# A change to a kernel

A Trainium2 kernel in Tile for eight cores. Each change is traced through the code before it is run; then its result is given, and at the end why.

## The inputs

From the reference program:

~~~python
D_MODEL = 1024
BATCH = 1
SEQ = 2048
DEPTH = 1
GRID_W = 64
CTX_LEN = 256
MLA_HEADS = 8
MLA_Q_RANK = 256
MLA_KV_RANK = 256
MLA_NOPE = 64
MLA_ROPE = 32
MLA_V = 64
MLA_SCALE = (MLA_NOPE + MLA_ROPE) ** -0.5
Q_BLOCK = 128
RET_HEADS = 4
RET_DK = 128
RET_DV = 128
RET_CHUNK = 128
D_FF = 2816
CONV_WIDTH = 3
ROPE_BASE = 10000.0
EPS = 1e-6
MLA_WIDTH = MLA_HEADS * MLA_V
RET_WIDTH = RET_HEADS * RET_DV
MIX_WIDTH = MLA_WIDTH + RET_WIDTH
IN_SIZES = (MLA_Q_RANK, MLA_KV_RANK, MLA_ROPE, RET_HEADS * RET_DK, RET_HEADS * RET_DK, RET_WIDTH, RET_WIDTH)
IN_SPLITS = tuple(int(v) for v in np.cumsum(IN_SIZES)[:-1])
IN_COLS = int(sum(IN_SIZES))
kernel_name = 'hybrid_mla_retention_dit_block'
_drawn_inputs = setup_float32
def setup_float32(seed: int = 0) -> dict:
    key = jax.random.key(0)
    ks = jax.random.split(key, 21)
    nrm = lambda k, shape, scale: jax.random.normal(k, shape, jnp.float32) * scale
    h = jnp.arange(RET_HEADS, dtype=jnp.float32)
    decay_init = jnp.log(-jnp.log(1.0 - 2.0 ** (-5.0 - h)))
    return {
        'x': nrm(ks[0], (BATCH, SEQ, D_MODEL), 1.0),
        'c': nrm(ks[1], (BATCH, D_MODEL), 1.0),
        'ctx': nrm(ks[2], (BATCH, CTX_LEN, D_MODEL), 1.0),
        'c_ctx': nrm(ks[3], (D_MODEL,), 1.0),
        'w_ada': nrm(ks[4], (DEPTH, D_MODEL, 6 * D_MODEL), 0.5 * D_MODEL ** -0.5),
        'b_ada': nrm(ks[5], (DEPTH, 6 * D_MODEL), 0.02),
        'g_norm1': 1.0 + nrm(ks[6], (DEPTH, D_MODEL), 0.02),
        'w_in': nrm(ks[7], (DEPTH, D_MODEL, IN_COLS), D_MODEL ** -0.5),
        'g_q': 1.0 + nrm(ks[8], (DEPTH, MLA_Q_RANK), 0.02),
        'w_uq': nrm(ks[9], (DEPTH, MLA_Q_RANK, MLA_HEADS * (MLA_NOPE + MLA_ROPE)), MLA_Q_RANK ** -0.5),
        'g_kv': 1.0 + nrm(ks[10], (DEPTH, MLA_KV_RANK), 0.02),
        'w_ukv': nrm(ks[11], (DEPTH, MLA_KV_RANK, MLA_HEADS * (MLA_NOPE + MLA_V)), MLA_KV_RANK ** -0.5),
        'ret_decay': decay_init[None, None, :] + nrm(ks[12], (DEPTH, 2, RET_HEADS), 0.05),
        'g_ret': 1.0 + nrm(ks[13], (DEPTH, RET_WIDTH), 0.02),
        'w_out': nrm(ks[14], (DEPTH, MIX_WIDTH, D_MODEL), MIX_WIDTH ** -0.5),
        'g_norm2': 1.0 + nrm(ks[15], (DEPTH, D_MODEL), 0.02),
        'w_up': nrm(ks[16], (DEPTH, D_MODEL, 2 * D_FF), D_MODEL ** -0.5),
        'conv_w': nrm(ks[17], (DEPTH, CONV_WIDTH, 2 * D_FF), CONV_WIDTH ** -0.5),
        'conv_b': nrm(ks[18], (DEPTH, 2 * D_FF), 0.02),
        'w_down': nrm(ks[19], (DEPTH, D_FF, D_MODEL), D_FF ** -0.5),
        'g_final': 1.0 + nrm(ks[20], (D_MODEL,), 0.02),
    }
def setup_float32(seed=0):
    import zlib
    import numpy as np
    out = dict(_drawn_inputs(seed))
    spreads = {}
    factors = {'ctx': 3.08,
     'c_ctx': 2.945,
     'g_norm1': 8.0,
     'g_q': 8.0,
     'w_uq': 3.984,
     'g_kv': 8.0,
     'g_ret': 8.0,
     'g_norm2': 8.0,
     'conv_b': 8.0,
     'g_final': 2.947}
    for name, (base, spread) in spreads.items():
        noise = np.random.default_rng([zlib.crc32(name.encode()), seed]).standard_normal(out[name].shape)
        drawn = base * np.exp(spread * noise) if base else spread * noise
        out[name] = __import__('jax').numpy.asarray(drawn.astype(out[name].dtype))
    for name, factor in factors.items():
        out[name] = (out[name] * factor).astype(out[name].dtype)
    return out
def setup_inputs():
    return {k: jnp.asarray(v).astype(jnp.bfloat16) for k, v in setup_float32(0).items()}
~~~

## The kernel

This version passes the check below. Parts that the changes do not touch are left out, as marked.

~~~python
import numpy as np
import ml_dtypes
import concourse.bass as bass
# ... lines 4 to 9 stand in the diff
ALU = mybir.AluOpType
AX = mybir.AxisListType
GROUPS = [list(range(8))]
EPS = 1e-6
MLA_SCALE = 96.0 ** -0.5
RET_SCALE = 128.0 ** -0.5
def input_shard_spec():
    ax = ("core_a", "core_b", "hbm")
    return {
# ... lines 19 to 50 left out
def kernel(tc, ins, outs):
    nc = tc.nc
    V, S, G, T, SY = nc.vector, nc.scalar, nc.gpsimd, nc.tensor, nc.sync
    pid = nc.partition_id()
# ... lines 55 to 61 left out
    with st:
        P = st.enter_context(tc.sbuf_pool(name="P", bufs=1))
        X = st.enter_context(tc.sbuf_pool(name="X", bufs=1))
        PS = st.enter_context(tc.psum_pool(name="PS", bufs=2))
# ... lines 66 to 71 left out
        def big(shape, dt=F32):
            return PS.tile(shape, dt, name="big", tag="big", bufs=2)
        def one(shape, dt=F32):
            return PS.tile(shape, dt, name="one", tag="one", bufs=2)
        w_in = xt([128, 8, 2592], BF, "w_in")
        w_ada1 = xt([128, 8, 256], BF, "w_ada1")
        w_ada2 = xt([128, 8, 512], BF, "w_ada2")
        hT = xt([128, 8, 256], BF, "hT")
        hcT = xt([128, 8, 256], BF, "hcT")
        xc = xt([128, 2, 1024], BF, "xc")
        w_uq = xt([128, 2, 768], BF, "w_uq")
        w_ukv = xt([128, 2, 8, 128], BF, "w_ukv")
        w_uo = xt([128, 2, 128], BF, "w_uo")
        w_cx = xt([128, 8, 192], BF, "w_cx")
        qk_s = xt([96, 8, 512], BF, "qk_s")
# ... lines 87 to 90 left out
        dtab = xt([128, 4, 384], BF, "dtab")
        xi = xt([128, 2, 4, 256], BF, "xi")
        rqk = xt([128, 2, 2, 512], BF, "rqk")
        rv = xt([128, 2, 512], BF, "rv")
        sg = xt([128, 2, 512], BF, "sg")
        kz = xt([128, 2, 2, 512], BF, "kz")
        Ssend = xt([128, 8, 2, 64], BF, "Ssend")
        Srecv = xt([128, 8, 2, 64], BF, "Srecv")
        Tst = xt([128, 8, 2, 64], F32, "Tst")
        Tsend = xt([128, 8, 2, 64], BF, "Tsend")
        Trecv = xt([128, 8, 2, 64], BF, "Trecv")
        assert xoff[0] <= 90112 + 39936, xoff
        late = {}
        def xo(shape, dt, name, offset):
            late[name] = X.tile(shape, dt, name=name, offset=offset)
            return late[name]
        ADA = 41472
        ident = P.tile([128, 128], BF, name="ident")
# ... lines 109 to 111 left out
        smB = P.tile([128, 128], BF, name="smB")
        smC = P.tile([128, 128], BF, name="smC")
        sT0 = P.tile([128, 16], F32, name="sT0")
        sTA = P.tile([128, 68], F32, name="sTA")
        sTB = P.tile([128, 88], F32, name="sTB")
        sTC = P.tile([128, 88], F32, name="sTC")
        gt1b = P.tile([128, 1024], BF, name="gt1b")
        gt2b = P.tile([128, 1024], BF, name="gt2b")
        gfb = P.tile([128, 1024], BF, name="gfb")
        modo1 = P.tile([128, 4], F32, name="modo1")
        moda1 = P.tile([128, 8, 4], F32, name="moda1")
        modo2 = P.tile([128, 4], F32, name="modo2")
        moda2 = P.tile([128, 8, 4], F32, name="moda2")
        mod2 = P.tile([128, 32], F32, name="mod2")
        SH = P.tile([128, 2, 8], F32, name="SH")
        AB = P.tile([128, 3, 8], F32, name="AB")
        gtb = P.tile([128, 16], BF, name="gtb")
        sil = P.tile([128, 16], F32, name="sil")
        silf = P.tile([128, 16], F32, name="silf")
        siluc = P.tile([128, 8, 2, 2], BF, name="siluc")
        neghalf = P.tile([128, 8], F32, name="neghalf")
        ones = P.tile([128, 1], BF, name="ones")
        lg = P.tile([128, 8], F32, name="lg")
        rdb = P.tile([128, 8], BF, name="rdb")
        grb = P.tile([128, 512], BF, name="grb")
# ... lines 137 to 139 left out
        QK = A2.tile([97, 8, 512], BF, name="QK")
        KTc = A2.tile([97, 256], BF, name="KTc")
        vs = A2.tile([128, 8, 2, 64], BF, name="vs")
        os_ = [A2.tile([128, 8, 64], BF, name="os%d" % t) for t in range(2)]
        or_ = [A2.tile([128, 8, 64], BF, name="or%d" % t) for t in range(2)]
        vr = A2.tile([128, 8, 2, 64], BF, name="vr")
        Vp = A2.tile([128, 18, 65], BF, name="Vp")
        oret = A2.tile([128, 2, 512], BF, name="oret")
        oT = A2.tile([128, 8, 256], BF, name="oT")
        def wt(shape, dt, tag, bufs=2):
            return A2.tile(shape, dt, name=tag, tag=tag, bufs=bufs)
# ... lines 151 to 153 left out
        S.activation(out=silf[:, 0:1], in_=neghalf[:, 0:1], func=ACT.Silu)
        S.dma_start(out=sm0[0:8, :], in_=ins["c"][0].rearrange("(a b) -> a b", b=128))
        S.dma_start(out=sm0[8:16, :], in_=ins["c_ctx"][:].rearrange("(a b) -> a b", b=128))
        wad = ins["w_ada"][0].rearrange("(k p) c -> p k c", p=128)
        SY.dma_start(out=x_sb[:], in_=ins["x"][0].rearrange("(t p) d -> p t d", p=128))
        SY.dma_start(out=w_ada1[:], in_=wad[:, :, bass.ds(256 * pid, 256)])
        win = ins["w_in"][0].rearrange("(k p) c -> p k c", p=128)
        SY.dma_start(out=w_in[:, :, 256:544], in_=win[:, :, 256:544])
        SY.dma_start(out=w_in[:, :, 0:256], in_=win[:, :, 0:256])
# ... lines 163 to 165 left out
        G.dma_start(out=smB[0:88, :], in_=cw[0:88])
        G.dma_start(out=smC[0:44, :], in_=cw[88:132])
        G.dma_start(out=smC[44:88, :], in_=ins["conv_b"][0].rearrange("(a b) -> a b", b=128))
        tp = one([128, 16], BF)
        T.transpose(tp[:], sm0[:], ident[0:16, 0:16])
        V.tensor_copy(out=sT0[:], in_=tp[:])
        S.activation(out=sil[:], in_=sT0[:], func=ACT.Silu)
        sv = sil[:].rearrange("p (v k) -> p k v", v=2)
        V.tensor_copy(out=siluc[:, :, 0, :], in_=sv)
        V.tensor_tensor(out=siluc[:, :, 1, :], in0=sv, in1=siluc[:, :, 0, :], op=ALU.subtract)
        pm = one([128, 2, 4])
        for j in range(2):
# ... lines 178 to 184 stand in the diff
        V.tensor_scalar(out=sTA[:, 8:16], in0=sTA[:, 8:16], scalar1=1.0, scalar2=None, op0=ALU.add)
        V.tensor_scalar(out=sTA[:, 32:40], in0=sTA[:, 32:40], scalar1=1.0, scalar2=None, op0=ALU.add)
        def rsqrt_cols(src, n, scale, tag, psum=False):
            r = wt([128, n], F32, tag + "r")
            t = wt([128, n], F32, tag + "m")
            V.tensor_scalar(out=t[:], in0=src, scalar1=scale, scalar2=EPS, op0=ALU.mult, op1=ALU.add)
            G.tensor_tensor(out=r[:], in0=t[:], in1=neghalf[:, 0:n], op=ALU.pow)
            return r
        def diag_T(src, tag):
            ss = wt([128, 2], F32, tag + "ss")
            for t in range(2):
                junk = wt([128, 1024], BF, "junk", 1)
                S.activation(out=junk[:], in_=src[:, t, :], func=ACT.Square, accum_out=ss[:, t:t + 1])
            r = rsqrt_cols(ss[:], 2, 1.0 / 1024, tag)
            rh = wt([128, 2], BF, tag + "h")
            rl = wt([128, 2], F32, tag + "l")
            V.tensor_copy(out=rh[:], in_=r[:])
            V.tensor_tensor(out=rl[:], in0=r[:], in1=rh[:], op=ALU.subtract)
            dg = wt([128, 2, 2, 128], BF, "dg", 1)
            for t in range(2):
                V.tensor_scalar(out=dg[:, t, 0, :], in0=ident[:], scalar1=r[:, t:t + 1], scalar2=None, op0=ALU.mult)
                V.tensor_scalar(out=dg[:, t, 1, :], in0=ident[:], scalar1=rl[:, t:t + 1], scalar2=None, op0=ALU.mult)
            halves = []
            for hf in range(2):
                ps = big([128, 4, 256])
                for k in range(4):
                    for t in range(2):
                        for e in range(2):
                            T.matmul(ps[:, k, t * 128:(t + 1) * 128], lhsT=src[:, t, (hf * 4 + k) * 128:(hf * 4 + k + 1) * 128], rhs=dg[:, t, e, :], start=(e == 0 and t == 0 and k % 2 == 0), stop=e == 1, skip_group_check=True)
                halves.append(ps)
            return halves
        def affine_T(halves, dst, a, b):
            for k in range(8):
                o = dst(k)
                i = halves[k // 4][:, k % 4, :]
                if k % 2 == 0:
                    S.activation(out=o, in_=i, func=ACT.Identity, scale=a(k), bias=b(k))
                else:
                    V.tensor_scalar(out=o, in0=i, scalar1=a(k), scalar2=b(k), op0=ALU.mult, op1=ALU.add)
# ... lines 224 to 230 left out
        V.tensor_copy(out=w_ukv[0:1, 0, 0, 0:1], in_=moda1[0:1, 0, 0:1])
        first = SY.dma_start(out=w_ukv[:], in_=ins["w_ukv"][0].rearrange("(k p) (h c) -> p k h c", p=128, c=128))
        with tc.issue_after(first.ins):
            SY.dma_start(out=ropem[:], in_=ropem_d[bass.ds(pid, 1)].rearrange("o p t f -> p (o t) f"))
            SY.dma_start(out=w_uq[:], in_=ins["w_uq"][0].rearrange("(k p) c -> p k c", p=128))
            SY.dma_start(out=w_in[:, :, 1056:1312], in_=win[:, :, 1056:1312])
            SY.dma_start(out=w_in[:, :, 1312:1568], in_=win[:, :, 1312:1568])
            SY.dma_start(out=rope[:], in_=rope_d[bass.ds(pid, 1)].rearrange("o p t f -> p (o t) f"))
            SY.dma_start(out=cst[:], in_=const_d[:])
            SY.dma_start(out=rdb[:], in_=ins["ret_decay"][0].rearrange("a b -> (a b)").partition_broadcast(128))
            for a in (1568, 1824):
                SY.dma_start(out=w_in[:, :, a:a + 256], in_=win[:, :, a:a + 256])
# ... lines 243 to 257 stand in the diff
            a = wt([128, n, f], dt, tag + "a", bufs)
            b = wt([128, n, f], dt, tag + "b", bufs)
            cb_ = cos.unsqueeze(1).to_broadcast([128, n, f])
            bv = b[:].rearrange("p n (g two w) -> p n g two w", g=g, two=2)
            xv = xin.rearrange("p n (g two w) -> p n g two w", g=g, two=2)
            sv_ = sin.rearrange("p (g two w) -> p g two w", g=g, two=2)
            def mul(o, i0, i1):
                if r is None:
                    V.tensor_tensor(out=o, in0=i0, in1=i1, op=ALU.mult)
# ... lines 267 to 283 left out
        def latents(i):
# ... lines 285 to 290 left out
            pss = PS.tile([128, 2], F32, name="pss", tag="m", bufs=1)
# ... lines 292 to 309 left out
        for t in range(2):
# ... lines 311 to 313 left out
                    T.matmul(pkv[:, 4 * n:4 * n + 4, :], lhsT=cT[:, 2 + k, t * 128:(t + 1) * 128], rhs=w_ukv[:, k, 4 * n:4 * n + 4, :], start=k == 0, stop=k == 1)
            S.activation(out=k_sb[:, t, :, 0:64], in_=pkv[:, :, 0:64], func=ACT.Identity, scale=rk_[:, t:t + 1])
            V.tensor_scalar(out=vs[:, :, t, :], in0=pkv[:, :, 64:128], scalar1=rk_[:, t:t + 1], scalar2=None, op0=ALU.mult)
            to_heads(k_sb, t, 256)
        for t in range(2):
            pq = big([128, 8, 128])
            for n in range(2):
                for k in range(2):
                    T.matmul(pq[:, 4 * n:4 * n + 4, 0:96], lhsT=cT[:, k, t * 128:(t + 1) * 128], rhs=w_uq[:, k, n * 384:(n + 1) * 384], start=k == 0, stop=k == 1)
# ... lines 323 to 330 stand in the diff
        V.tensor_scalar(out=lg[:], in0=lg[:], scalar1=-1.0, scalar2=None, op0=ALU.mult)
        zeta = wt([128, 2, 2, 4], F32, "zeta", 1)
        for dr in range(2):
            for t in range(2):
                c0 = 1280 + dr * 2 + t
                V.tensor_tensor(out=zeta[:, dr, t, :], in0=lg[:, dr * 4:dr * 4 + 4], in1=cst[:, c0:c0 + 1].to_broadcast([128, 4]), op=ALU.mult)
        S.activation(out=zeta[:], in_=zeta[:], func=ACT.Exp)
        zown = wt([128, 2, 2], F32, "zown", 1)
        gown = wt([128, 2], F32, "gown", 1)
        hown = pid // 2
        V.tensor_copy(out=zown[:].unsqueeze(3), in_=zeta[:, :, :, bass.ds(hown, 1)])
        V.tensor_copy(out=gown[:].unsqueeze(2), in_=lg[:].rearrange("p (d h) -> p d h", d=2)[:, :, bass.ds(hown, 1)])
        S.activation(out=gown[:], in_=gown[:], func=ACT.Exp, scale=256.0)
# ... lines 344 to 350 left out
        def proj(t, c0):
            pp = one([128, 512])
            for k in range(8):
                T.matmul(pp[:], lhsT=hT[:, k, t * 128:(t + 1) * 128], rhs=w_in[:, k, c0:c0 + 512], start=k == 0, stop=k == 7)
            return pp
        def rproj(qk, c0, cs):
            for t in range(2):
                pp = proj(t, c0)
                raw = wt([128, 512], BF, "raw")
                S.copy(out=raw[:], in_=pp[:])
                rope_apply(rqk[:, qk, t, :].rearrange("p (h d) -> p h d", h=4), raw[:].rearrange("p (h d) -> p h d", h=4),
                           rope[:, t, cs:cs + 128], rope[:, t, cs + 128:cs + 256], 4, 1, 64, "rr")
        rproj(1, 1056, 256)
        for t in range(2):
            pp = proj(t, 1568)
            S.copy(out=rv[:, t, :], in_=pp[:])
        for dr in range(2):
            for t in range(2):
                V.tensor_tensor(out=kz[:, dr, t, :].rearrange("p (h d) -> p h d", h=4), in0=rqk[:, 1, t, :].rearrange("p (h d) -> p h d", h=4),
                                in1=zeta[:, dr, t, :].unsqueeze(2).to_broadcast([128, 4, 128]), op=ALU.mult)
            pst = one([128, 512])
            for h in range(4):
# ... lines 373 to 516 stand in the diff
                lq = QK[0:96, 4 * (j % 2) + t, (j // 2) * 128:(j // 2) * 128 + 128]
                for c in range(2):
                    pb = big([128, 2, 512])
                    for n in range(2):
                        s0 = c * 4 + n * 2
                        T.matmul(pb[:, n, :], lhsT=lq, rhs=QK[0:96, s0:s0 + 2, 256:512], start=True, stop=True)
                    V.tensor_reduce(out=mx[:, t, c:c + 1], in_=pb[:], axis=AX.XY, op=ALU.max)
                pb = one([128, 512])
                T.matmul(pb[:, 0:256], lhsT=lq, rhs=KTc[0:96, :], start=True, stop=True)
                V.tensor_reduce(out=mx[:, t, 2:3], in_=pb[:, 0:256], axis=AX.X, op=ALU.max)
            nm = wt([128, 4], BF, "nm")
            V.tensor_reduce(out=nm[:], in_=mx[:], axis=AX.X, op=ALU.max, negate=True)
            pm = PS.tile([128, 512], F32, name="pmm", tag="m", bufs=1)
            for t in range(4):
                T.matmul(pm[:, t * 128:(t + 1) * 128], lhsT=nm[:, t:t + 1].to_broadcast([128, 128]), rhs=ident[:], start=True, stop=True)
            V.tensor_copy(out=QK[96:97, 4 * (j % 2):4 * (j % 2) + 4, (j // 2) * 128:(j // 2) * 128 + 128], in_=pm[96:97, :].rearrange("p (a b) -> p a b", a=4))
        def attend(j):
            po = PS.tile([128, 4, 65], F32, name="po", tag="o", bufs=1)
            rq = QK[0:97, 4 * (j % 2):4 * (j % 2) + 4, (j // 2) * 128:(j // 2) * 128 + 128]
            for kt in range(18):
                ps = one([128, 512])
                lk = QK[0:97, kt // 2, 256 + (kt % 2) * 128:384 + (kt % 2) * 128] if kt < 16 else KTc[0:97, (kt - 16) * 128:(kt - 15) * 128]
                T.matmul(ps[:], lhsT=lk, rhs=rq, start=True, stop=True)
# ... lines 540 to 556 stand in the diff
                T.transpose(pot[:, p, :], or_[t][:, 2 * p:2 * p + 2, :].rearrange("p a c -> p (a c)"), ident[:])
            V.tensor_copy(out=oT[:, 0:4, t * 128:(t + 1) * 128], in_=pot[:])
            pp = big([128, 2, 512])
            for n in range(2):
                T.matmul(pp[:, n, :], lhsT=ident[:], rhs=x_sb[:, t, n * 512:(n + 1) * 512], start=True, stop=False)
            for i, k in enumerate((4, 5, 6, 7, 0, 1, 2, 3)):
                for n in range(2):
                    T.matmul(pp[:, n, :], lhsT=oT[:, k, t * 128:(t + 1) * 128], rhs=w_o[:, k, n * 512:(n + 1) * 512], start=False, stop=i == 7)
            pf = pp[:].rearrange("p a b -> p (a b)")
# ... lines 566 to 579 stand in the diff
                    S.activation(out=o, in_=ps[:, k, :], func=ACT.Identity, scale=AB[:, 2, k:k + 1], bias=mod2[:, 8 + k:9 + k])
# ... lines 581 to 595 stand in the diff
        def w1(j):
            return sTB[:, 44 + j:45 + j]
        def w2(j):
# ... lines 599 to 605 stand in the diff
        A2s.close()
        B = st.enter_context(tc.sbuf_pool(name="B", bufs=2, reuse_waits="tile"))
        act = xo([128, 22, 256], BF, "act", 90112 + 28704)
        w_dn = B.tile([128, 22, 1024], BF, name="w_dn", bufs=1)
        wdn = ins["w_down"][0].rearrange("(k p) c -> p k c", p=128)
        V.tensor_copy(out=w_dn[0:1, 0, 0:1], in_=hal[0:1, 1, 0:1])
        first = SY.dma_start(out=w_dn[:, 0:2, :], in_=wdn[:, 0:2, :])
        with tc.issue_after(first.ins):
# ... lines 614 to 632 left out
        for j in range(22):
# ... lines 634 to 636 left out
            S.activation(out=sgm[:], in_=g[:], func=ACT.Silu)
            G.tensor_tensor(out=act[:, j, :], in0=a[:], in1=sgm[:], op=ALU.mult)
        gath = xo([128, 2, 8, 1024], BF, "gath", 0)
        oview = outs[0][0].rearrange("(r t p) d -> p t r d", t=2, p=128)
        for t in range(2):
            pd = big([128, 2, 512])
            for k in range(22):
                for n in range(2):
# ... lines 645 to 659 stand in the diff
~~~

## The check

Each version is built for the chip and then run in the instruction-level simulator with its race detector on. The run must end, and the outputs must be finite and agree with the reference within bounds. A version can fail by a data race, a semaphore race, a deadlock, NaN or inf, wrong values, a read of memory that it has not written, or a refusal by the build. The simulator fills memory that was never written with NaN and refuses most reads of bytes that still belong to an earlier tile. Tile gives a tile its slot at its first write; tiles of one tag take their slots in the order in which the code first writes them, while other ready work may be reordered; a deadlock over slots is found when the kernel is built.

## Change 1, to the kernel above

~~~diff
--- before.py
+++ after.py
@@ -4,6 +4,7 @@
 from concourse import mybir
 from concourse.masks import make_identity
 from concourse.kernels.custom_comms import mesh
+from concourse.libnrt import PhysicalAddress, get_dma_mask_from_physical, logical_to_physical_core_id
 BF = mybir.dt.bfloat16
 F32 = mybir.dt.float32
 ACT = mybir.ActivationFunctionType
@@ -178,7 +179,7 @@
             for k in range(8):
                 T.matmul(pm[:, j, :], lhsT=w_ada1[:, k, j * 128:(j + 1) * 128], rhs=siluc[:, k].rearrange("p h v -> p (h v)"), start=k == 0 and j == 0, stop=k == 7, skip_group_check=True)
         V.tensor_reduce(out=modo1[:].rearrange("p (j v) -> p j v", v=2), in_=pm[:].rearrange("p j (h v) -> p j v h", h=2), axis=AX.X, op=ALU.add)
-        mesh.tile_mesh_allgather_device(tc, moda1[:], modo1[:], "R p f -> S p R f", replica_groups=GROUPS)
+        mesh.tile_mesh_allgather_device(tc, moda1[:], modo1[:], "R p f -> S p R f", replica_groups=GROUPS, stream="x1")
         tp = one([128, 68], BF)
         T.transpose(tp[:], smA[0:68, :], ident[0:68, 0:68])
         V.tensor_copy(out=sTA[:], in_=tp[:])
@@ -243,15 +244,6 @@
             SY.dma_start(out=xc[:], in_=ins["ctx"][0].rearrange("(t p) d -> p t d", p=128))
             for a in (544, 800):
                 SY.dma_start(out=w_in[:, :, a:a + 256], in_=win[:, :, a:a + 256])
-            SY.dma_start(out=w_cx[:, :, 0:128], in_=win[:, :, bass.ds(1056 + 128 * (pid // 2), 128)])
-            SY.dma_start(out=w_cx[:, :, 128:192], in_=win[:, :, bass.ds(1568 + 64 * pid, 64)])
-            SY.dma_start(out=w_uo[:], in_=ins["w_ukv"][0].rearrange("(k p) c -> p k c", p=128)[:, :, bass.ds(128 * pid, 128)])
-            for a in (2080, 2336):
-                SY.dma_start(out=w_in[:, :, a:a + 256], in_=win[:, :, a:a + 256])
-            SY.dma_start(out=grb[:], in_=ins["g_ret"][0].partition_broadcast(128))
-            SY.dma_start(out=w_ada2[:, 0:4], in_=wad[:, 0:4, bass.ds(2048 + 512 * pid, 512)])
-            SY.dma_start(out=w_ada2[:, 4:8], in_=wad[:, 4:8, bass.ds(2048 + 512 * pid, 512)])
-            SY.dma_start(out=gfb[:], in_=ins["g_final"][:].partition_broadcast(128))
         def rope_apply(out, xin, cos, sin, n, g, w, tag, dt=BF, r=None):
             f = g * 2 * w
             bufs = 2 if n * f < 512 else 1
@@ -323,8 +315,16 @@
             S.activation(out=q_sb[:, t, :, 0:64], in_=pq[:, :, 0:64], func=ACT.Identity, scale=rq_[:, t:t + 1])
             rope_apply(q_sb[:, t, :, 64:96], pq[:, :, 64:96], ropem[:, t, 0:32], ropem[:, t, 32:64], 8, 2, 8, "qr", F32, rq_[:, t:t + 1])
             to_heads(q_sb, t, 0)
-        mesh.tile_mesh_alltoall_device(tc, QK[0:96], qk_s[:], replica_groups=GROUPS)
-        mesh.tile_mesh_alltoall_device(tc, vr[:].rearrange("p s t c -> p s (t c)"), vs[:].rearrange("p s t c -> p s (t c)"), replica_groups=GROUPS)
+        mesh.tile_mesh_alltoall_device(tc, QK[0:96], qk_s[:], replica_groups=GROUPS, stream="x2")
+        mesh.tile_mesh_alltoall_device(tc, vr[:].rearrange("p s t c -> p s (t c)"), vs[:].rearrange("p s t c -> p s (t c)"), replica_groups=GROUPS, stream="x3")
+        V.tensor_copy(out=w_in[0:1, 0, 2080:2081], in_=QK[0:1, 0, 0:1])
+        first = SY.dma_start(out=w_in[:, :, 2080:2336], in_=win[:, :, 2080:2336])
+        with tc.issue_after(first.ins):
+            SY.dma_start(out=w_in[:, :, 2336:2592], in_=win[:, :, 2336:2592])
+            SY.dma_start(out=grb[:], in_=ins["g_ret"][0].partition_broadcast(128))
+            SY.dma_start(out=w_ada2[:, 0:4], in_=wad[:, 0:4, bass.ds(2048 + 512 * pid, 512)])
+            SY.dma_start(out=w_ada2[:, 4:8], in_=wad[:, 4:8, bass.ds(2048 + 512 * pid, 512)])
+            SY.dma_start(out=gfb[:], in_=ins["g_final"][:].partition_broadcast(128))
         V.memset(QK[96:97, :, 256:512], 1.0)
         V.memset(KTc[96:97, :], 1.0)
         S.activation(out=lg[:], in_=rdb[:], func=ACT.Exp)
@@ -373,144 +373,7 @@
                 for t in range(2):
                     T.matmul(pst[:, h * 128:(h + 1) * 128], lhsT=kz[:, dr, t, h * 128:(h + 1) * 128], rhs=rv[:, t, h * 128:(h + 1) * 128], start=t == 0 and h == 0, stop=t == 1, skip_group_check=True)
             S.copy(out=Ssend[:, :, dr, :], in_=pst[:].rearrange("p (s c) -> p s c", c=64))
-        mesh.tile_mesh_alltoall_device(tc, Srecv[:].rearrange("p s d c -> p s (d c)"), Ssend[:].rearrange("p s d c -> p s (d c)"), replica_groups=GROUPS)
-        xch = diag_T(xc, "nx")
-        affine_T(xch, lambda k: hcT[:, k, :], lambda k: AB[:, 1, k:k + 1], lambda k: SH[:, 1, k:k + 1])
-        cTc = wt([128, 2, 256], BF, "cTc", 1)
-        sqc = wt([128, 2, 256], BF, "sqc", 1)
-        kc_sb = wt([128, 2, 96], BF, "kc_sb", 1)
-        vc = wt([128, 2, 64], BF, "vc", 1)
-        kcz = wt([128, 2, 2, 128], BF, "kcz", 1)
-        pcc = one([128, 2, 256])
-        for j in range(2):
-            for k in range(8):
-                T.matmul(pcc[:, j, :], lhsT=w_in[:, k, 256 + j * 128:384 + j * 128], rhs=hcT[:, k, :], start=k == 0 and j == 0, stop=k == 7, skip_group_check=True)
-            S.activation(out=sqc[:, j, :], in_=pcc[:, j, :], func=ACT.Square)
-            V.tensor_scalar(out=cTc[:, j, :], in0=pcc[:, j, :], scalar1=sTA[:, 66 + j:67 + j], scalar2=None, op0=ALU.mult)
-        pss = PS.tile([128, 2], F32, name="pss", tag="m", bufs=1)
-        for t in range(2):
-            for j in range(2):
-                T.matmul(pss[:, t:t + 1], lhsT=sqc[:, j, t * 128:(t + 1) * 128], rhs=ones[:], start=j == 0 and t == 0, stop=j == 1, skip_group_check=True)
-        rc_ = rsqrt_cols(pss[:], 2, 1.0 / 256, "cc", True)
-        pb = one([128, 2, 256])
-        for t in range(2):
-            for k in range(8):
-                T.matmul(pb[:, t, 0:32], lhsT=hcT[:, k, t * 128:(t + 1) * 128], rhs=w_in[:, k, 512:544], start=k == 0 and t == 0, stop=k == 7, skip_group_check=True)
-            for k in range(8):
-                T.matmul(pb[:, t, 32:224], lhsT=hcT[:, k, t * 128:(t + 1) * 128], rhs=w_cx[:, k, :], start=False, stop=k == 7, skip_group_check=True)
-        V.tensor_copy(out=kc_sb[:, :, 64:96], in_=pb[:, :, 0:32])
-        S.copy(out=vc[:], in_=pb[:, :, 160:224])
-        for dr in range(2):
-            for t in range(2):
-                V.tensor_scalar(out=kcz[:, dr, t, :], in0=pb[:, t, 32:160], scalar1=zown[:, dr, t:t + 1], scalar2=None, op0=ALU.mult)
-        pv = one([128, 2, 128])
-        for t in range(2):
-            for k in range(2):
-                T.matmul(pv[:, t, :], lhsT=cTc[:, k, t * 128:(t + 1) * 128], rhs=w_uo[:, k, :], start=k == 0 and t == 0, stop=k == 1, skip_group_check=True)
-            S.activation(out=kc_sb[:, t, 0:64], in_=pv[:, t, 0:64], func=ACT.Identity, scale=rc_[:, t:t + 1])
-            V.tensor_scalar(out=Vp[:, 16 + t, 0:64], in0=pv[:, t, 64:128], scalar1=rc_[:, t:t + 1], scalar2=None, op0=ALU.mult)
-        pkt = one([128, 2, 128], BF)
-        for t in range(2):
-            T.transpose(pkt[0:96, t, :], kc_sb[:, t, :], ident[:])
-        V.tensor_copy(out=KTc[0:96, :].rearrange("p (t c) -> p t c", t=2), in_=pkt[0:96])
-        V.memset(Vp[:, :, 64:65], 1.0)
-        V.tensor_copy(out=Vp[:, 0:16, 0:64], in_=vr[:].rearrange("p r t c -> p (r t) c"))
-        pst = PS.tile([128, 2, 64], F32, name="pst", tag="m", bufs=1)
-        for dr in range(2):
-            for t in range(2):
-                T.matmul(pst[:, dr, :], lhsT=kcz[:, dr, t, :], rhs=vc[:, t, :], start=t == 0 and dr == 0, stop=t == 1, skip_group_check=True)
-        V.tensor_copy(out=Tst[:, 0, 0, :], in_=pst[:, 0, :])
-        V.tensor_copy(out=Tst[:, 7, 1, :], in_=pst[:, 1, :])
-        for c in range(7):
-            V.scalar_tensor_tensor(out=Tst[:, c + 1, 0, :], in0=Tst[:, c, 0, :], scalar=gown[:, 0:1], in1=Srecv[:, c, 0, :], op0=ALU.mult, op1=ALU.add)
-            V.scalar_tensor_tensor(out=Tst[:, 6 - c, 1, :], in0=Tst[:, 7 - c, 1, :], scalar=gown[:, 1:2], in1=Srecv[:, 7 - c, 1, :], op0=ALU.mult, op1=ALU.add)
-        S.copy(out=Tsend[:], in_=Tst[:])
-        mesh.tile_mesh_alltoall_device(tc, Trecv[:].rearrange("p s d c -> p s (d c)"), Tsend[:].rearrange("p s d c -> p s (d c)"), replica_groups=GROUPS)
-        pm = PS.tile([128, 4, 2], F32, name="pm2", tag="m", bufs=1)
-        for j in range(4):
-            for k in range(8):
-                T.matmul(pm[:, j, :], lhsT=w_ada2[:, k, j * 128:(j + 1) * 128], rhs=siluc[:, k, :, 0], start=k == 0 and j == 0, stop=k == 7, skip_group_check=True)
-        V.tensor_reduce(out=modo2[:], in_=pm[:], axis=AX.X, op=ALU.add)
-        mesh.tile_mesh_allgather_device(tc, moda2[:], modo2[:], "R p f -> S p R f", replica_groups=GROUPS)
-        V.tensor_tensor(out=mod2[:], in0=moda2[:].rearrange("p r j -> p (r j)"), in1=sTA[:, 16:48], op=ALU.add)
-        V.tensor_tensor(out=AB[:, 2, :], in0=mod2[:, 16:24], in1=sTA[:, 56:64], op=ALU.mult)
-        V.tensor_copy(out=gtb[:, 0:8], in_=mod2[:, 0:8])
-        V.tensor_copy(out=gtb[:, 8:16], in_=mod2[:, 24:32])
-        rproj(0, 544, 0)
-        for t in range(2):
-            pp = proj(t, 2080)
-            sgt = wt([128, 512], BF, "raw")
-            S.activation(out=sgt[:], in_=pp[:], func=ACT.Silu)
-            V.tensor_tensor(out=sg[:, t, :], in0=sgt[:], in1=grb[:], op=ALU.mult)
-        qkT = xo([128, 8, 256], BF, "qkT", ADA)
-        qx = xo([128, 2, 4, 256], BF, "qx", ADA + 4096)
-        attd = xo([128, 4, 2, 256], BF, "attd", ADA + 8192)
-        for t in range(2):
-            ptr = one([128, 8, 128], BF)
-            for qk in range(2):
-                for h in range(4):
-                    T.transpose(ptr[:, qk * 4 + h, :], rqk[:, qk, t, h * 128:(h + 1) * 128], ident[:])
-            S.copy(out=qkT[:, :, t * 128:(t + 1) * 128], in_=ptr[:])
-        for dr in range(2):
-            V.tensor_tensor(out=qx[:, dr], in0=qkT[:, 0:4, :], in1=xi[:, dr], op=ALU.mult)
-        for h in range(4):
-            pat = one([128, 2, 256])
-            for k in range(2):
-                T.matmul(pat[:, k, :], lhsT=qkT[:, 4 + h, k * 128:(k + 1) * 128], rhs=qkT[:, h, :], start=True, stop=True)
-            for k in range(2):
-                V.tensor_tensor(out=attd[:, h, k, :], in0=pat[:, k, :], in1=dtab[:, h, (1 - k) * 128:(3 - k) * 128], op=ALU.mult)
-        for t in range(2):
-            py = one([128, 4, 128])
-            for h in range(4):
-                for k in range(2):
-                    T.matmul(py[:, h, :], lhsT=attd[:, h, k, t * 128:(t + 1) * 128], rhs=rv[:, k, h * 128:(h + 1) * 128], start=k == 0 and h == 0, stop=False, skip_group_check=True)
-                for dr in range(2):
-                    T.matmul(py[:, h, :], lhsT=qx[:, dr, h, t * 128:(t + 1) * 128], rhs=Trecv[:, 2 * h:2 * h + 2, dr, :], start=False, stop=dr == 1, skip_group_check=True)
-            bst = wt([128, 4, 6], F32, "bst")
-            mv = wt([128, 4, 2], F32, "mv")
-            for h in range(4):
-                V.bn_stats(out=bst[:, h, :], in_=py[:, h, :])
-                V.bn_aggr(out=mv[:, h, :], in_=bst[:, h, :])
-            r = rsqrt_cols(mv[:, :, 1], 4, 1.0, "gn")
-            nb = wt([128, 4], F32, "nb")
-            V.scalar_tensor_tensor(out=nb[:], in0=mv[:, :, 0], scalar=-1.0, in1=r[:], op0=ALU.mult, op1=ALU.mult)
-            yn = wt([128, 4, 128], BF, "yn")
-            for h in range(4):
-                S.activation(out=yn[:, h, :], in_=py[:, h, :], func=ACT.Identity, scale=r[:, h:h + 1], bias=nb[:, h:h + 1])
-            V.tensor_tensor(out=oret[:, t, :], in0=yn[:].rearrange("p h d -> p (h d)"), in1=sg[:, t, :], op=ALU.mult)
-            pot = one([128, 4, 128], BF)
-            for h in range(4):
-                T.transpose(pot[:, h, :], oret[:, t, h * 128:(h + 1) * 128], ident[:])
-            V.tensor_copy(out=oT[:, 4:8, t * 128:(t + 1) * 128], in_=pot[:])
-        w_o = xo([128, 8, 1024], BF, "w_o", 90112)
-        wup = ins["w_up"][0].rearrange("(k p) c -> p k c", p=128)
-        w_up = [None] * 22
-        order = []
-        for i in range(22):
-            j = (i // 2) + 11 * (i % 2)
-            w_up[j] = xo([128, 8, 256], BF, "w_up%d" % j, i * 4096)
-            order.append(j)
-        V.tensor_copy(out=w_up[0][0:1, 0, 0:1], in_=Trecv[0:1, 0, 0, 0:1])
-        first = SY.dma_start(out=w_up[0][:], in_=wup[:, :, 0:256])
-        wov = ins["w_out"][0].rearrange("(k p) c -> p k c", p=128)
-        with tc.issue_after(first.ins):
-            for i, j in enumerate(order):
-                if i == 12:
-                    for q in range(4):
-                        SY.dma_start(out=w_o[:, 2 * q:2 * q + 2], in_=wov[:, 2 * q:2 * q + 2])
-                if i > 0:
-                    SY.dma_start(out=w_up[j][:], in_=wup[:, :, j * 256:(j + 1) * 256])
-        for (src, dst) in ((smB, sTB), (smC, sTC)):
-            tp = one([128, 88], BF)
-            T.transpose(tp[:], src[0:88, :], ident[0:88, 0:88])
-            V.tensor_copy(out=dst[:], in_=tp[:])
-        for g, dst in ((0, gt1b), (1, gt2b)):
-            pg = big([128, 8, 128])
-            for k in range(8):
-                T.matmul(pg[:, k, :], lhsT=gtb[:, g * 8 + k:g * 8 + k + 1].to_broadcast([128, 128]), rhs=ident[:], start=True, stop=True)
-            S.copy(out=dst[:], in_=pg[:].rearrange("p k c -> p (k c)"))
-        for k in range(8):
-            V.tensor_tensor(out=w_o[:, k, :], in0=w_o[:, k, :], in1=gt1b[:], op=ALU.mult)
+        mesh.tile_mesh_alltoall_device(tc, Srecv[:].rearrange("p s d c -> p s (d c)"), Ssend[:].rearrange("p s d c -> p s (d c)"), replica_groups=GROUPS, stream="x4")
         def maxpass(j):
             mx = wt([128, 4, 3], F32, "mx")
             for t in range(4):
@@ -540,17 +403,138 @@
                 pt = wt([128, 512], BF, "pt", 4)
                 S.activation(out=pt[:], in_=ps[:], func=ACT.Exp, scale=MLA_SCALE)
                 for t in range(4):
-                    T.matmul(po[:, t, :], lhsT=pt[:, t * 128:(t + 1) * 128], rhs=Vp[:, kt, :], start=(kt == 0 and t == 0), stop=kt == 17, skip_group_check=True)
+                    last = T.matmul(po[:, t, :], lhsT=pt[:, t * 128:(t + 1) * 128], rhs=Vp[:, kt, :], start=(kt == 0 and t == 0), stop=kt == 17, skip_group_check=True)
             rc = wt([128, 4], F32, "rc")
             V.reciprocal(out=rc[:], in_=po[:, :, 64])
             V.tensor_tensor(out=os_[j // 2][:, 4 * (j % 2):4 * (j % 2) + 4], in0=po[:, :, 0:64], in1=rc[:].unsqueeze(2).to_broadcast([128, 4, 64]), op=ALU.mult)
-        xn = xo([128, 2, 1024], F32, "xn", 90112 + 16384)
-        h2T = xo([128, 8, 258], BF, "h2T", 90112 + 24576)
+            return last
+        V.tensor_copy(out=w_uo[:], in_=w_ukv[:, :, bass.ds(pid, 1), :].rearrange("p k o c -> p k (o c)"))
+        V.tensor_copy(out=w_cx[:, :, 0:128], in_=w_in[:, :, bass.ds(1056 + 128 * (pid // 2), 128)])
+        V.tensor_copy(out=w_cx[:, :, 128:192], in_=w_in[:, :, bass.ds(1568 + 64 * pid, 64)])
+        xch = diag_T(xc, "nx")
+        affine_T(xch, lambda k: hcT[:, k, :], lambda k: AB[:, 1, k:k + 1], lambda k: SH[:, 1, k:k + 1])
+        cTc = wt([128, 2, 256], BF, "cTc", 1)
+        sqc = wt([128, 2, 256], BF, "sqc", 1)
+        kc_sb = wt([128, 2, 96], BF, "kc_sb", 1)
+        vc = wt([128, 2, 64], BF, "vc", 1)
+        kcz = wt([128, 2, 2, 128], BF, "kcz", 1)
+        pcc = one([128, 2, 256])
+        for j in range(2):
+            for k in range(8):
+                T.matmul(pcc[:, j, :], lhsT=w_in[:, k, 256 + j * 128:384 + j * 128], rhs=hcT[:, k, :], start=k == 0 and j == 0, stop=k == 7, skip_group_check=True)
+            S.activation(out=sqc[:, j, :], in_=pcc[:, j, :], func=ACT.Square)
+            V.tensor_scalar(out=cTc[:, j, :], in0=pcc[:, j, :], scalar1=sTA[:, 66 + j:67 + j], scalar2=None, op0=ALU.mult)
+        pss = PS.tile([128, 2], F32, name="pss", tag="m", bufs=1)
+        for t in range(2):
+            for j in range(2):
+                T.matmul(pss[:, t:t + 1], lhsT=sqc[:, j, t * 128:(t + 1) * 128], rhs=ones[:], start=j == 0 and t == 0, stop=j == 1, skip_group_check=True)
+        rc_ = rsqrt_cols(pss[:], 2, 1.0 / 256, "cc", True)
+        pb = one([128, 2, 256])
+        for t in range(2):
+            for k in range(8):
+                T.matmul(pb[:, t, 0:32], lhsT=hcT[:, k, t * 128:(t + 1) * 128], rhs=w_in[:, k, 512:544], start=k == 0 and t == 0, stop=k == 7, skip_group_check=True)
+            for k in range(8):
+                T.matmul(pb[:, t, 32:224], lhsT=hcT[:, k, t * 128:(t + 1) * 128], rhs=w_cx[:, k, :], start=False, stop=k == 7, skip_group_check=True)
+        V.tensor_copy(out=kc_sb[:, :, 64:96], in_=pb[:, :, 0:32])
+        S.copy(out=vc[:], in_=pb[:, :, 160:224])
+        for dr in range(2):
+            for t in range(2):
+                V.tensor_scalar(out=kcz[:, dr, t, :], in0=pb[:, t, 32:160], scalar1=zown[:, dr, t:t + 1], scalar2=None, op0=ALU.mult)
+        pv = one([128, 2, 128])
+        for t in range(2):
+            for k in range(2):
+                T.matmul(pv[:, t, :], lhsT=cTc[:, k, t * 128:(t + 1) * 128], rhs=w_uo[:, k, :], start=k == 0 and t == 0, stop=k == 1, skip_group_check=True)
+            S.activation(out=kc_sb[:, t, 0:64], in_=pv[:, t, 0:64], func=ACT.Identity, scale=rc_[:, t:t + 1])
+            V.tensor_scalar(out=Vp[:, 16 + t, 0:64], in0=pv[:, t, 64:128], scalar1=rc_[:, t:t + 1], scalar2=None, op0=ALU.mult)
+        pkt = one([128, 2, 128], BF)
+        for t in range(2):
+            T.transpose(pkt[0:96, t, :], kc_sb[:, t, :], ident[:])
+        V.tensor_copy(out=KTc[0:96, :].rearrange("p (t c) -> p t c", t=2), in_=pkt[0:96])
+        V.memset(Vp[:, :, 64:65], 1.0)
+        V.tensor_copy(out=Vp[:, 0:16, 0:64], in_=vr[:].rearrange("p r t c -> p (r t) c"))
+        pst = PS.tile([128, 2, 64], F32, name="pst", tag="m", bufs=1)
+        for dr in range(2):
+            for t in range(2):
+                T.matmul(pst[:, dr, :], lhsT=kcz[:, dr, t, :], rhs=vc[:, t, :], start=t == 0 and dr == 0, stop=t == 1, skip_group_check=True)
+        maxpass(0)
+        V.tensor_copy(out=Tst[:, 0, 0, :], in_=pst[:, 0, :])
+        V.tensor_copy(out=Tst[:, 7, 1, :], in_=pst[:, 1, :])
+        for c in range(7):
+            V.scalar_tensor_tensor(out=Tst[:, c + 1, 0, :], in0=Tst[:, c, 0, :], scalar=gown[:, 0:1], in1=Srecv[:, c, 0, :], op0=ALU.mult, op1=ALU.add)
+            V.scalar_tensor_tensor(out=Tst[:, 6 - c, 1, :], in0=Tst[:, 7 - c, 1, :], scalar=gown[:, 1:2], in1=Srecv[:, 7 - c, 1, :], op0=ALU.mult, op1=ALU.add)
+        S.copy(out=Tsend[:], in_=Tst[:])
+        mesh.tile_mesh_alltoall_device(tc, Trecv[:].rearrange("p s d c -> p s (d c)"), Tsend[:].rearrange("p s d c -> p s (d c)"), replica_groups=GROUPS, stream="x5")
+        pm = PS.tile([128, 4, 2], F32, name="pm2", tag="m", bufs=1)
+        for j in range(4):
+            for k in range(8):
+                T.matmul(pm[:, j, :], lhsT=w_ada2[:, k, j * 128:(j + 1) * 128], rhs=siluc[:, k, :, 0], start=k == 0 and j == 0, stop=k == 7, skip_group_check=True)
+        V.tensor_reduce(out=modo2[:], in_=pm[:], axis=AX.X, op=ALU.add)
+        mesh.tile_mesh_allgather_device(tc, moda2[:], modo2[:], "R p f -> S p R f", replica_groups=GROUPS, stream="x0")
+        V.tensor_tensor(out=mod2[:], in0=moda2[:].rearrange("p r j -> p (r j)"), in1=sTA[:, 16:48], op=ALU.add)
+        V.tensor_tensor(out=AB[:, 2, :], in0=mod2[:, 16:24], in1=sTA[:, 56:64], op=ALU.mult)
+        V.tensor_copy(out=gtb[:, 0:8], in_=mod2[:, 0:8])
+        V.tensor_copy(out=gtb[:, 8:16], in_=mod2[:, 24:32])
+        rproj(0, 544, 0)
+        for t in range(2):
+            pp = proj(t, 2080)
+            sgt = wt([128, 512], BF, "raw")
+            S.activation(out=sgt[:], in_=pp[:], func=ACT.Silu)
+            V.tensor_tensor(out=sg[:, t, :], in0=sgt[:], in1=grb[:], op=ALU.mult)
+        qkT = xo([128, 8, 256], BF, "qkT", ADA)
+        qx = xo([128, 2, 4, 256], BF, "qx", ADA + 4096)
+        attd = xo([128, 4, 2, 256], BF, "attd", ADA + 8192)
+        for t in range(2):
+            ptr = one([128, 8, 128], BF)
+            for qk in range(2):
+                for h in range(4):
+                    T.transpose(ptr[:, qk * 4 + h, :], rqk[:, qk, t, h * 128:(h + 1) * 128], ident[:])
+            S.copy(out=qkT[:, :, t * 128:(t + 1) * 128], in_=ptr[:])
+        for dr in range(2):
+            V.tensor_tensor(out=qx[:, dr], in0=qkT[:, 0:4, :], in1=xi[:, dr], op=ALU.mult)
+        for h in range(4):
+            pat = one([128, 2, 256])
+            for k in range(2):
+                T.matmul(pat[:, k, :], lhsT=qkT[:, 4 + h, k * 128:(k + 1) * 128], rhs=qkT[:, h, :], start=True, stop=True)
+            for k in range(2):
+                V.tensor_tensor(out=attd[:, h, k, :], in0=pat[:, k, :], in1=dtab[:, h, (1 - k) * 128:(3 - k) * 128], op=ALU.mult)
+        for (src, dst) in ((smB, sTB), (smC, sTC)):
+            tp = one([128, 88], BF)
+            T.transpose(tp[:], src[0:88, :], ident[0:88, 0:88])
+            V.tensor_copy(out=dst[:], in_=tp[:])
+        for g, dst in ((0, gt1b), (1, gt2b)):
+            pg = big([128, 8, 128])
+            for k in range(8):
+                T.matmul(pg[:, k, :], lhsT=gtb[:, g * 8 + k:g * 8 + k + 1].to_broadcast([128, 128]), rhs=ident[:], start=True, stop=True)
+            S.copy(out=dst[:], in_=pg[:].rearrange("p k c -> p (k c)"))
         hs = P.tile([128, 8, 2], BF, name="hs")
         hal = P.tile([128, 10, 16], BF, name="hal")
         V.memset(hal[:], 0.0)
+        def ret_out():
+            for t in range(2):
+                py = one([128, 4, 128])
+                for h in range(4):
+                    for k in range(2):
+                        T.matmul(py[:, h, :], lhsT=attd[:, h, k, t * 128:(t + 1) * 128], rhs=rv[:, k, h * 128:(h + 1) * 128], start=k == 0 and h == 0, stop=False, skip_group_check=True)
+                    for dr in range(2):
+                        T.matmul(py[:, h, :], lhsT=qx[:, dr, h, t * 128:(t + 1) * 128], rhs=Trecv[:, 2 * h:2 * h + 2, dr, :], start=False, stop=dr == 1, skip_group_check=True)
+                bst = wt([128, 4, 6], F32, "bst")
+                mv = wt([128, 4, 2], F32, "mv")
+                for h in range(4):
+                    V.bn_stats(out=bst[:, h, :], in_=py[:, h, :])
+                    V.bn_aggr(out=mv[:, h, :], in_=bst[:, h, :])
+                r = rsqrt_cols(mv[:, :, 1], 4, 1.0, "gn")
+                nb = wt([128, 4], F32, "nb")
+                V.scalar_tensor_tensor(out=nb[:], in0=mv[:, :, 0], scalar=-1.0, in1=r[:], op0=ALU.mult, op1=ALU.mult)
+                yn = wt([128, 4, 128], BF, "yn")
+                for h in range(4):
+                    S.activation(out=yn[:, h, :], in_=py[:, h, :], func=ACT.Identity, scale=r[:, h:h + 1], bias=nb[:, h:h + 1])
+                V.tensor_tensor(out=oret[:, t, :], in0=yn[:].rearrange("p h d -> p (h d)"), in1=sg[:, t, :], op=ALU.mult)
+                pot = one([128, 4, 128], BF)
+                for h in range(4):
+                    T.transpose(pot[:, h, :], oret[:, t, h * 128:(h + 1) * 128], ident[:])
+                V.tensor_copy(out=oT[:, 4:8, t * 128:(t + 1) * 128], in_=pot[:])
         def exchange_o(t):
-            mesh.tile_mesh_alltoall_device(tc, or_[t][:], os_[t][:], replica_groups=GROUPS)
+            mesh.tile_mesh_alltoall_device(tc, or_[t][:], os_[t][:], replica_groups=GROUPS, stream="o%d" % t)
         def oproj(t):
             pot = one([128, 4, 128], BF)
             for p in range(4):
@@ -566,14 +550,14 @@
             ss = wt([128, 1], F32, "n2ss")
             junk = wt([128, 1024], BF, "junk", 1)
             S.activation(out=junk[:], in_=pf, func=ACT.Square, accum_out=ss[:])
-            V.tensor_copy(out=xn[:, t, :], in_=pf)
+            xb = wt([128, 1024], BF, "xh", 1)
+            V.tensor_copy(out=xb[:], in_=pf)
             r = rsqrt_cols(ss[:], 1, 1.0 / 1024, "n2")
-            xh = wt([128, 1024], BF, "xh", 2)
-            S.activation(out=xh[:, 0:512], in_=pf[:, 0:512], func=ACT.Identity, scale=r[:, 0:1])
-            V.tensor_scalar(out=xh[:, 512:1024], in0=xn[:, t, 512:1024], scalar1=r[:, 0:1], scalar2=None, op0=ALU.mult)
-            ps = one([128, 8, 128], BF)
-            for k in range(8):
-                T.transpose(ps[:, k, :], xh[:, k * 128:(k + 1) * 128], ident[:])
+            dg = wt([128, 128], BF, "dg2", 1)
+            V.tensor_scalar(out=dg[:], in0=ident[:], scalar1=r[:, 0:1], scalar2=None, op0=ALU.mult)
+            ps = big([128, 8, 128])
+            for k in range(8):
+                T.matmul(ps[:, k, :], lhsT=xb[:, k * 128:(k + 1) * 128], rhs=dg[:], start=True, stop=True)
             for k in range(8):
                 o = h2T[:, k, 1 + t * 128:129 + t * 128]
                 if k % 2 == 0:
@@ -581,15 +565,42 @@
                 else:
                     V.tensor_scalar(out=o, in0=ps[:, k, :], scalar1=AB[:, 2, k:k + 1], scalar2=mod2[:, 8 + k:9 + k], op0=ALU.mult, op1=ALU.add)
             V.tensor_copy(out=hs[:, :, t:t + 1], in_=h2T[:, :, 1 + t * 255:2 + t * 255])
-        maxpass(0)
-        for j in range(4):
-            if j < 3:
-                maxpass(j + 1)
-            attend(j)
-            if j % 2 == 1:
-                exchange_o(j // 2)
-            if j == 2:
-                oproj(0)
+            S.copy(out=xn[:, t, :], in_=pf)
+        maxpass(1)
+        last = attend(0)
+        with tc.issue_after(last.ins):
+            ret_out()
+        w_o = xo([128, 8, 1024], BF, "w_o", 90112)
+        wup = ins["w_up"][0].rearrange("(k p) c -> p k c", p=128)
+        w_up = [None] * 22
+        order = []
+        for i in range(22):
+            j = (i // 2) + 11 * (i % 2)
+            w_up[j] = xo([128, 8, 256], BF, "w_up%d" % j, i * 4096)
+            order.append(j)
+        V.tensor_copy(out=w_up[0][0:1, 0, 0:1], in_=Trecv[0:1, 0, 0, 0:1])
+        first = SY.dma_start(out=w_up[0][:], in_=wup[:, :, 0:256])
+        wov = ins["w_out"][0].rearrange("(k p) c -> p k c", p=128)
+        with tc.issue_after(first.ins):
+            for i, j in enumerate(order):
+                if i == 12:
+                    for q in range(4):
+                        SY.dma_start(out=w_o[:, 2 * q:2 * q + 2], in_=wov[:, 2 * q:2 * q + 2])
+                if i > 0:
+                    SY.dma_start(out=w_up[j][:], in_=wup[:, :, j * 256:(j + 1) * 256])
+        xn = xo([128, 2, 1024], F32, "xn", 90112 + 16384)
+        h2T = xo([128, 8, 258], BF, "h2T", 90112 + 24576)
+        maxpass(2)
+        attend(1)
+        exchange_o(0)
+        for k in range(8):
+            G.tensor_tensor(out=w_o[:, k, :], in0=w_o[:, k, :], in1=gt1b[:], op=ALU.mult)
+        maxpass(3)
+        last = attend(2)
+        with tc.issue_after(last.ins):
+            oproj(0)
+        attend(3)
+        exchange_o(1)
         oproj(1)
         def w0(j):
             return sTB[:, j:j + 1]
@@ -599,7 +610,7 @@
             return sTC[:, j:j + 1]
         def cb(j):
             return sTC[:, 44 + j:45 + j]
-        mesh.tile_mesh_allgather_device(tc, hal[:, 1:9, :], hs[:].rearrange("p k v -> p (k v)"), "R p f -> S p R f", replica_groups=GROUPS)
+        mesh.tile_mesh_allgather_device(tc, hal[:, 1:9, :], hs[:].rearrange("p k v -> p (k v)"), "R p f -> S p R f", replica_groups=GROUPS, stream="x2")
         hv = hal[:].rearrange("p r (k v) -> p r k v", v=2)
         V.tensor_copy(out=h2T[:, :, 0:1], in_=hv[:, bass.ds(pid, 1), :, 1].rearrange("p o k -> p k o"))
         V.tensor_copy(out=h2T[:, :, 257:258], in_=hv[:, bass.ds(pid + 2, 1), :, 0].rearrange("p o k -> p k o"))
@@ -645,15 +656,37 @@
                     T.matmul(pd[:, n, :], lhsT=act[:, k, t * 128:(t + 1) * 128], rhs=w_dn[:, k, n * 512:(n + 1) * 512], start=k == 0, stop=k == 21)
             f1 = xo([128, 1024], F32, "f1%d" % t, 32768 + t * 8192)
             xf = xo([128, 1024], F32, "xf%d" % t, 36864 + t * 8192)
-            V.tensor_tensor(out=f1[:], in0=pd[:].rearrange("p a b -> p (a b)"), in1=gt2b[:], op=ALU.mult)
-            V.tensor_tensor(out=xf[:], in0=f1[:], in1=xn[:, t, :], op=ALU.add)
-            fs = B.tile([128, 1], F32, name="fs", tag="fs", bufs=2)
-            S.activation(out=f1[:], in_=xf[:], func=ACT.Square, accum_out=fs[:])
+            pdf = pd[:].rearrange("p a b -> p (a b)")
+            fs = B.tile([128, 2], F32, name="fs", tag="fs", bufs=2)
+            for hf in range(2):
+                c_ = slice(hf * 512, hf * 512 + 512)
+                V.tensor_tensor(out=f1[:, c_], in0=pdf[:, c_], in1=gt2b[:, c_], op=ALU.mult)
+                V.tensor_tensor(out=xf[:, c_], in0=f1[:, c_], in1=xn[:, t, c_], op=ALU.add)
+                S.activation(out=f1[:, c_], in_=xf[:, c_], func=ACT.Square, accum_out=fs[:, hf:hf + 1])
             fm = B.tile([128, 1], F32, name="fm", tag="fm", bufs=2)
             fr = B.tile([128, 1], F32, name="fr", tag="fr", bufs=2)
-            V.tensor_scalar(out=fm[:], in0=fs[:], scalar1=1.0 / 1024, scalar2=EPS, op0=ALU.mult, op1=ALU.add)
+            V.tensor_tensor(out=fm[:], in0=fs[:, 0:1], in1=fs[:, 1:2], op=ALU.add)
+            V.tensor_scalar(out=fm[:], in0=fm[:], scalar1=1.0 / 1024, scalar2=EPS, op0=ALU.mult, op1=ALU.add)
             G.tensor_tensor(out=fr[:], in0=fm[:], in1=neghalf[:, 0:1], op=ALU.pow)
             fo = xo([128, 1024], BF, "fo%d" % t, 49152 + t * 2048)
             V.scalar_tensor_tensor(out=fo[:], in0=xf[:], scalar=fr[:, 0:1], in1=gfb[:], op0=ALU.mult, op1=ALU.mult)
-            mesh.tile_mesh_allgather_device(tc, gath[:, t], fo[:], "R p f -> S p R f", replica_groups=GROUPS)
-            SY.dma_start(out=oview[:, t], in_=gath[:, t])
+            with tc.collective(replica_groups=GROUPS, shared_outs=[gath[:]], sems=1, stream="f%d" % t) as cc:
+                (recv,) = cc.sems
+                for arm in tc.SwitchCoreId([mybir.EngineType.Pool], n=128):
+                    rank = arm.logical % 8
+                    home = logical_to_physical_core_id(arm.logical - rank, arm.node_id_4, trn_type="TRN2")
+                    tgt = PhysicalAddress.from_phys(home)
+                    if rank != 0:
+                        cc.remote_dma(gath[:, t, rank, :], fo[:], remote_sem=recv, pid=tgt.pnc, routing_id=tgt.rid,
+                                      dma_engine_mask=get_dma_mask_from_physical(arm.pa.phys, home))
+                    else:
+                        cc.wait_entry_barrier(synchronizes=[gath[:, t]])
+                        total = 0
+                        for r_ in range(1, 8):
+                            src = logical_to_physical_core_id(arm.logical + r_, arm.node_id_4, trn_type="TRN2")
+                            total += bin(get_dma_mask_from_physical(src, home)).count("1")
+                        cc.wait_inc(recv, total, acquire=[gath[:, t]])
+            with tc.If(pid == 0):
+                SY.dma_start(out=oview[:, t, 0], in_=fo[:])
+                for r_ in range(1, 8):
+                    SY.dma_start(out=oview[:, t, r_], in_=gath[:, t, r_])
~~~

### Trace

1. Hunks in order.
   - An import of three `libnrt` helpers.
   - `stream="x1"` on the first allgather.
   - SY loads of `w_cx`, `w_uo`, late `w_in`, `grb`, `w_ada2` and `gfb` removed from the early block.
   - `x2` and `x3` on the QK and V alltoalls; a one-element V copy into `w_in` from `QK`, then late loads behind it.
   - The middle block moved below `attend`; `x4` on the Ssend exchange.
   - `attend` returns its last matmul; `w_uo` and `w_cx` come from V copies; `maxpass(0)` now sits between the `pst` matmuls and their readers; `ret_out` becomes a function.
   - `oproj` transposes through `dg2` into a `big` tile and writes `xn` last.
   - The tail is an explicit sequence; the `w_o` scaling is on G.
   - The halo allgather uses `x2`; the output is gathered to rank 0 in halves with `fs [128,2]`.

2. Removed loads: who writes those bytes now? `w_uo[:]` takes `w_ukv[:, :, bass.ds(pid, 1), :]`, shape [128,2,1,128] merged to [128,2,128]. Column 128*pid of the flat 1024 is head pid, so the values match. `w_cx[:, :, 0:128]` takes `w_in` from 1056+128*(pid//2): pid 0 reads 1056..1183, pid 7 reads 1440..1567, loaded by the 1056 and 1312 transfers. The other part takes 1568+64*pid: pid 7 ends at 2080, inside the 1568 and 1824 loads. Both copies are SBUF bf16 on V with a run-time offset, a form `zown` already uses. All columns have a writer earlier in the code.

3. Late loads: `V.tensor_copy(out=w_in[0:1, 0, 2080:2081], in_=QK[0:1, 0, 0:1])` reads bytes the QK alltoall delivers. The load of 2080:2336 then overwrites that element, a write after a write on one tile that Tile orders. Could V, waiting here, hold back another core's send? Sends need only `to_heads` work earlier in the code, so no cycle forms. `w_in` 2080:2592, `grb`, `w_ada2` and `gfb` are all read further down: `proj(t, 2080)`, `sg`, `pm2`, `fo`.

4. PSUM tag "m", bufs=1. `pst` is written, then `maxpass(0)` writes `pmm` under the same tag, and only after it in the text does V read `pst` into `Tst`. Is this a slot deadlock? `pmm`'s first matmul waits for `pst`'s release. That release needs `V.tensor_copy(out=Tst[:, 0, 0, :], in_=pst[:, 0, :])` and the [7,1] copy, which need only the `pst` matmuls and `Tst`. The later V copy into `QK[96:97, ...]` is not ready until `pmm` exists, so the ready `Tst` copies can be placed ahead of it. The write order stays pst, pmm(0), pm2, pmm(1), and pm2 needs only `w_ada2` and `siluc`. No circle.

5. Other PSUM tags: big 2x2 banks, one 2, m 1, o 1, giving 8. In `oproj`, `pp` holds one big slot until `S.copy(out=xn[:, t, :], in_=pf)`, and the new `ps = big([128, 8, 128])` (4096 bytes, two banks) takes the other. Is a third needed before `pp` goes? No: `ps` is read by the affine loop, and the `xn` copy needs only `pp`. Each of the four matmuls per bank has `start=True`; the Trainium skill's PSUM page says this clears bits over the bank but not the data, and no later matmul accumulates there, so earlier columns survive.

6. New transpose: lhsT is `xb` [128 tokens,128 features], rhs is diag(r), so out = xb.T·diag(r), feature rows by token columns, as `h2T` needs. Both operands are bf16. Formerly x*r was rounded once; now x and r are each rounded, and r's error is common to a token, at most about 2^-8. Comparable bf16 roundings stand throughout; this is not an error of kind.

7. `issue_after(last.ins)`: `attend(0)` returns the kt=17, t=3 matmul. `ret_out` matmuls follow it on T. Do they need something later? They use `attd`, `qx`, `rv` and `Trecv` (x5, sent from `Tsend`, which needs `Srecv`, `pst` and `gown`). None depends on later T work. `oproj(0)` waits on `or_[0]`, from `exchange_o(0)` after `attend(1)`; `os_[0]` has j=0 and j=1 both written. `attend(3)` behind it needs no data from `oproj(0)`, and all cores send o0 before reaching it.

8. maxpass order: 0, then 1, attend(0), 2, attend(1), 3, attend(2), attend(3). Each `attend(j)` follows `maxpass(j)`; row 96 at 256:512 and `KTc` row 96 are memset earlier. `KTc[0:96]` and `Vp` are filled before `maxpass(0)` and `attend(0)`.

9. X offsets: `qkT` 41472..45568, `qx` ..49664, `attd` ..53760, over `w_ada1` and `w_ada2`, whose readers come first. `w_up` tiles 10 to 13 of the order cover those bytes; `ret_out` reads `qx` and `attd` before the `w_up` code, so their writes follow it through tile release. `w_o` 90112..106496, `xn` ..114688 and `h2T` ..118816 do not overlap one another, and they are named before any `oproj` call. `ret_out`'s use of `rv`, `sg` and `Trecv` also precedes them.

10. G scaling: `w_o`, `gt1b` bf16 in SBUF, legal on G. `gt1b` is written by S from `pg` earlier. `oproj(0)` comes after it, and G's `pow` calls for `ret_out` precede it.

11. Streams: x0 to x5, o0, o1, f0 and f1 are distinct except `x2`, used for QK and again for the halo. The halo depends through `hs` on attention output, so the first use is locally finished. Peers still inside it? A core's halo send follows its `or_[1]`, which needs every core's `os_[1]`, hence every core's completed QK receive. How the left-out library keys its semaphores cannot be read here.

12. Tail halves: c_ = 0:512 and 512:1024. `f1`, `xf`, then Square into `f1` with `accum_out=fs[:, hf:hf+1]`; `fm` sums both, then scale and EPS. Same total.

13. Final gather: ranks 1 to 7 send `fo` to `gath[:, t, rank, :]` on home; rank 0 waits for the sum of mask bit counts over r_=1..7. Each sender's mask uses `get_dma_mask_from_physical(arm.pa.phys, home)` and the counter uses (src, home): the same pair. Can an increment of t=0 meet the wait of t=1? Each collective asks for its own semaphore and stream. Overwriting rank 0's `w_up` bytes at 0..32768 early is guarded by `shared_outs=[gath[:]]`; whether `remote_dma` takes the barrier for senders is library code not printed.

14. Output: slot 0 comes from local `fo`, slots 1..7 from `gath` after `acquire`; `gath[:, t, 0]` is never written and never read. Only pid 0 writes `outs` now. Are other cores' outputs checked? The output placement is not visible in the printed lines, so this stays a risk and not a finding.

15. Weighing: no certain fault appears. The riskiest new access is the remote write into rank 0's `gath`, closed by the entry barrier and `cc.wait_inc(recv, total, acquire=[gath[:, t]])`; next is `pmm` behind `pst`, closed by the ready `Tst` copies. Remaining doubt lies with stream reuse and the rank-0-only output. The forecast is a pass.

Verdict before the run: it passes the check (chance of passing: 69 in 100).

### Result

The version passed the check.

## Why change 1 passed

A near version read memory that it had not written, or went out of bounds:

~~~text
concourse.bass_interp.WorkerFailure: Worker process crashed during simulation: 2 (exit code 1)
Worker 2 raised RuntimeError: Attempt to read data for sbuf tensor gath_2930 (id: 426) accessed memory that's potentially conflicting with
- w_up11_1350 (line 106, id: 174)
~~~

From that version to this one:

~~~diff
--- before.py
+++ after.py
@@ -687,5 +687,6 @@
                             total += bin(get_dma_mask_from_physical(src, home)).count("1")
                         cc.wait_inc(recv, total, acquire=[gath[:, t]])
-            SY.dma_start(out=oview[:, t, 0], in_=fo[:])
-            for r_ in range(1, 8):
-                (SY if r_ % 2 else S).dma_start(out=oview[:, t, r_], in_=gath[:, t, r_])
+            with tc.If(pid == 0):
+                SY.dma_start(out=oview[:, t, 0], in_=fo[:])
+                for r_ in range(1, 8):
+                    SY.dma_start(out=oview[:, t, r_], in_=gath[:, t, r_])
~~~

The easiest break was the output step. Only rank 0's `gath` is filled: the arms with `rank != 0` push `fo` to the home core, and `cc.wait_inc(recv, total, acquire=[gath[:, t]])` stands only in the rank 0 arm. On the other cores nothing writes `gath`, and its 32768 bytes at offset 0 lie over the `w_up` tiles.

The near version copied `gath[:, t, r_]` to `oview` on every core. Worker 2 stopped on a read of `gath` against `w_up11`. `order` puts `w_up11` second, at bytes 4096 to 8191, and slots 2 and 3 of t=0 lie there. The message does not name the reading line; the likely one is the loop's slot 2 or 3 copy.

`with tc.If(pid == 0):` keeps those reads to the core that received the data. There slots 1 to 7 have senders, slot 0 comes from local `fo`, and the reads of `gath[:, t]` wait for the declared count. The rule is the check's own, and the message shows it: most reads of bytes that still belong to an earlier tile are refused. On the other cores nothing writes `gath`, so no `wait_inc` could have helped elsewhere.

On a chip. No chip run of this version is shown, and a pass in the simulator leaves that open.

The trace in hindsight. The forecast was right. Step 14 came nearest: it matched slots 1 to 7 to `gath` after `acquire` and noted that only pid 0 writes `outs`. It never said that the other cores hold no `gath` data, so the guard's purpose was missed and the rank-0 output was listed as a risk.

Step 13 is false in "rank 0 waits for the sum of mask bit counts": `wait_inc` executes nothing by default; later accesses to `gath[:, t]` wait.

The recounted offsets and bank totals hold. The pass settles for the simulator the doubts on the `x2` reuse, `pmm` behind `pst`, and core 0 alone writing the output. Steps 11 and 13 rested partly on library code not printed.

To carry over. When an all-gather becomes a gather to one core, check that every read of the receive buffer is confined to that core; elsewhere the buffer is unwritten and may overlay earlier tiles.
